# A change to a kernel

A Trainium2 kernel in Tile. Each change is traced through the code before it is run; then its result is given, and at the end why.

## The inputs

From the reference program:

~~~python
D_MODEL = 1024
BATCH = 1
SEQ = 1024
DEPTH = 1
CTX_LEN = 256
GRID_W = 64
W_LRU = 1024
LRU_HEADS = 16
LRU_HEAD_DIM = W_LRU // LRU_HEADS
CONV_W = 4
LRU_C = 8.0
W_FFT = 512
FFT_GROUPS = 4
FFT_GROUP_DIM = W_FFT // FFT_GROUPS
W_POOL = 512
POOL_WINDOWS = (2, 4, 8, 16)
POOL_GROUPS = len(POOL_WINDOWS)
POOL_GROUP_DIM = W_POOL // POOL_GROUPS
N_BRANCH = 3
IN_COLS = 2 * W_LRU + 2 * W_FFT + 2 * W_POOL + N_BRANCH * D_MODEL
SPLIT_POINTS = tuple(int(v) for v in np.cumsum([W_LRU, W_LRU, W_FFT, W_FFT, W_POOL, W_POOL]))
RMS_EPS = 1e-6
POS_BASE = 10000.0
kernel_name = "hybrid_rglru_fourier_pool_dit"
_first_inputs = setup_inputs
_narrow_inputs = setup_inputs
~~~

The reference program's inputs, by name, type and shape:

~~~text
x: float32 [1, 1024, 1024]
c: float32 [1, 1024]
ctx: float32 [1, 256, 1024]
c_ctx: float32 [1024]
norm_g: float32 [1, 1024]
ada_w: float32 [1, 1024, 3072]
ada_b: float32 [1, 3072]
w_in: float32 [1, 1024, 7168]
conv_w: float32 [1, 4, 1024]
conv_b: float32 [1, 1024]
lru_wa: float32 [1, 2, 16, 64, 64]
lru_ba: float32 [1, 2, 1024]
lru_wx: float32 [1, 2, 16, 64, 64]
lru_bx: float32 [1, 2, 1024]
lru_lam: float32 [1, 2, 1024]
fft_w: float32 [1, 4, 128, 128]
pool_w: float32 [1, 4, 128, 128]
pool_scale: float32 [1, 512]
proj_a: float32 [1, 1024, 1024]
proj_b: float32 [1, 512, 1024]
proj_c: float32 [1, 512, 1024]
w_out: float32 [1, 1024, 1024]
final_g: float32 [1024]
~~~

## The kernel

This version passes the check below. Parts that the changes do not touch are left out, as marked.

~~~python
from contextlib import ExitStack
import concourse.bass as bass
import concourse.tile as tile
from concourse import mybir
from concourse._compat import with_exitstack
F32 = mybir.dt.float32
F32R = mybir.dt.float32r
AF = mybir.ActivationFunctionType
ALU = mybir.AluOpType
D = 1024
T = 1024
TC = 256
NK = 8
HALF = 512
EPS = 1e-6
WINS = (2, 4, 8, 16)
O_NG, O_AB, O_CW, O_CB, O_BA, O_BX, O_LAM, O_PS = 0, 8, 32, 64, 72, 88, 104, 120
N_SMALL = 124
B_ULRU, B_ZLRU, B_UF, B_ZF, B_UP, B_ZP, B_G = 0, 8, 16, 20, 24, 28, 32
@with_exitstack
def tile_hybrid_mixer(
    ctx: ExitStack,
    tc: tile.TileContext,
    xT: bass.AP,
    cT: bass.AP,
    cc: bass.AP,
    ada: bass.AP,
    w_in: bass.AP,
    bdw: bass.AP,
# ... lines 30 to 45 left out
):
    nc = tc.nc
    V, S, G, PE, SP = nc.vector, nc.scalar, nc.gpsimd, nc.tensor, nc.sync
    const = ctx.enter_context(tc.tile_pool(name="const", bufs=1))
    p4 = ctx.enter_context(tc.tile_pool(name="p4", bufs=37))
    p5 = ctx.enter_context(tc.tile_pool(name="p5", bufs=9))
    p2 = ctx.enter_context(tc.tile_pool(name="p2", bufs=4))
    p1 = ctx.enter_context(tc.tile_pool(name="p1", bufs=2))
    pacc = ctx.enter_context(tc.tile_pool(name="pacc", bufs=3, space=bass.MemoryType.PSUM))
    psm = ctx.enter_context(tc.tile_pool(name="psm", bufs=2, space=bass.MemoryType.PSUM))
    def f4(name, shape=(128, 1024)):
        return p4.tile(list(shape), F32, tag="t4", name=name)
    def f5(name, n=1280):
        return p5.tile([128, n], F32, tag="t5", name=name)
    def f2(name, shape=(128, 512)):
        return p2.tile(list(shape), F32, tag="t2", name=name)
    def r4(name, shape=(128, 1024)):
        return p4.tile(list(shape), F32R, tag="t4", name=name)
    def r5(name, n=1280):
        return p5.tile([128, n], F32R, tag="t5", name=name)
    def r2(name, shape=(128, 512)):
        return p2.tile(list(shape), F32R, tag="t2", name=name)
    def acc(name):
        return pacc.tile([128, 1024], F32, tag="acc", name=name)
    def sm(name):
        return psm.tile([128, 512], F32, tag="sm", name=name)
    def f(t):
        return t.bitcast(F32)
    def act(o, i, func=AF.Identity, **kw):
        S.activation(out=o, in_=i, func=func, **kw)
    def tt(o, a, b, op):
        V.tensor_tensor(o, a, b, op=op)
    def stt(o, a, s, b, op0, op1, **kw):
        V.scalar_tensor_tensor(o, a, s, b, op0=op0, op1=op1, **kw)
    def dump(name, ap):
        if dbg is not None and name in dbg:
            SP.dma_start(out=dbg[name], in_=ap)
    def split(hi, lo, src, eng="act", low="dve"):
        if eng == "act":
            S.copy(hi, src)
        elif eng == "pool":
            G.tensor_scalar(hi, src, 1.0, 0.0, op0=ALU.mult, op1=ALU.add)
        else:
            V.tensor_copy(hi, src)
        (G if low == "pool" else V).tensor_tensor(lo, src, f(hi), op=ALU.subtract)
    class Weight:
        def __init__(self, name, src, shape=(128, NK, 128), two=False):
            self.name, self.shape, self.two = name, shape, two
            self.raw = (f2 if two else f4)(name + "_f", shape)
            SP.dma_start(out=self.raw, in_=src)
        def mk(self):
            mk = r2 if self.two else r4
            self.hi, self.lo = mk(self.name + "_h", self.shape), mk(self.name + "_l", self.shape)
            return self.hi
        def low(self):
            tt(self.lo, self.raw, f(self.hi), ALU.subtract)
            self.raw = None
        def ready(self, eng="act", low="dve"):
            if self.raw is not None:
                self.mk()
                split(self.hi, self.lo, self.raw, eng, low)
                self.raw = None
            return self
    class Queue:
        AHEAD = 2
        def __init__(self, items):
            self.items, self.made, self.pos = items, [], 0
        def load(self, n):
            while len(self.made) < min(n, len(self.items)):
                key, src, shape, two = self.items[len(self.made)]
                self.made.append((key, Weight(key, src, shape, two)))
        def start(self):
            self.load(self.AHEAD)
        def get(self, key):
            for k, w in self.made:
                if k == key:
                    return w
            raise KeyError(key)
        def take(self, key, eng="act", ahead=1):
            assert self.items[self.pos][0] == key, (key, self.items[self.pos][0])
            self.load(self.pos + 1 + max(self.AHEAD, ahead))
            w = self.made[self.pos][1].ready(eng)
            for n in range(ahead):
                if self.pos + 1 + n < len(self.made):
                    self.made[self.pos + 1 + n][1].ready(eng)
            self.made[self.pos] = (key, None)
            self.pos += 1
            return w
    def mm3(o, pairs, first=True, last=True):
        n = len(pairs)
        for i, (wh, wl, xh, xl) in enumerate(pairs):
            PE.matmul(out=o, lhsT=wl, rhs=xh, start=first and i == 0, stop=False)
            PE.matmul(out=o, lhsT=wh, rhs=xl, start=False, stop=False)
            PE.matmul(out=o, lhsT=wh, rhs=xh, start=False, stop=last and i == n - 1)
    sml = const.tile([128, N_SMALL], F32, name="sml")
    pos = const.tile([128, 320], F32, name="pos")
    ones = const.tile([128, 128], F32, name="ones")
    edge = const.tile([128, 26], F32, name="edge")
    eps = const.tile([128, 1], F32, name="eps")
    sc = const.tile([128, 160], F32, name="sc")
    b1 = sc[:, 0:8]
    gsc = [sc[:, 8:16], sc[:, 16:24]]
    shc = [sc[:, 24:32], sc[:, 32:40]]
    gtc = sc[:, 40:48]
    c8 = sc[:, 48:64]
    c4 = sc[:, 64:80]
    tmp = [sc[:, 80 + 16 * i:96 + 16 * i] for i in range(4)]
    rss = sc[:, 144:160]
    hh = [None] * NK
    hl = [None] * NK
    ch = [None] * 2
    cl = [None] * 2
    def hs(k, h):
        sl = slice(h * HALF, (h + 1) * HALF)
        return hh[k][:, sl], hl[k][:, sl]
    def proj_half(o, w, h, ks=range(NK), **kw):
        mm3(o[:, h * HALF:(h + 1) * HALF],
            [(w.hi[:, k, :], w.lo[:, k, :]) + hs(k, h) for k in ks], **kw)
    def in_block(b):
        return w_in[b]
    KK = (128, NK, 128)
    def item(key):
# ... lines 168 to 170 left out
                return key, in_block(b + int(key[-1])), KK, False
        n = int(key[-1])
        if key[:-1] == "bd":
            return key, bdw[n], (128, 4, 128), True
        if key[:-1] == "pa":
            return key, pa[n], KK, False
        if key[:-1] == "pb":
            return key, pb[n], (128, 4, 128), True
        return key, pc[n], KK, False
    seq = ("u1 z2 z3 z4 bd0 g0 bd1 u2 z5 bd2 u3 z6 bd3 u4 z7 bd4 u5 g1 bd5 u6 g2 bd6 u7 g3 bd7 g4 "
           "g5 pa0 pa1 g6 pa2 g7 pa3 pa4 pa5 pa6 pa7 "
           "UF0 UF1 ZF0 UF2 ZF1 UF3 ZF2 UP3 ZF3 UP2 UP1 UP0 ZP3 ZP2 ZP1 ZP0 "
           "h0 pb0 h1 pb1 h2 pb2 h3 pb3 h4 pb4 h5 pb5 h6 pb6 h7 pb7 i0 i1 i2 i3 i4 i5 i6 i7 "
           "pc0 pc1 pc2 pc3").split()
    queue = Queue([item(k) for k in seq])
    with tc.manual_schedule():
        later = []
        def flush():
            todo = later[:]
            later.clear()
            for t in todo:
                t()
        V.memset(eps, EPS)
        warm = p2.tile([128, 512], F32, tag="t2", name="warm")
        G.memset(warm, 0.5)
        G.memset(ones, 1.0)
        act(rss[:, 0:1], eps, AF.Exp)
        SP.dma_start(out=sml, in_=small)
        SP.dma_start(out=pos, in_=k_pos)
        xt = [f4(f"x{k}") for k in range(NK)]
        ada_t = {}
        def load_ada(k):
            for n in (8 + k, k):
                ada_t[n] = f5(f"ada{n}", 1024) if n in (14, 15) else f4(f"ada{n}")
                SP.dma_start(out=ada_t[n], in_=ada[n])
        sb = [f5("sb0", 1024), f5("sb1", 1024)]
        wt = {}
        for k in range(NK):
            SP.dma_start(out=xt[k], in_=xT[k])
        SP.dma_start(out=sb[0], in_=cc[0:1, :].to_broadcast([128, 1024]))
        load_ada(0)
        wt["u0"] = Weight("wu0", in_block(B_ULRU))
        load_ada(1)
        wt["z0"] = Weight("wz0", in_block(B_ZLRU))
        load_ada(2)
        wt["z1"] = Weight("wz1", in_block(B_ZLRU + 1))
        load_ada(3)
        SP.dma_start(out=sb[1], in_=cc[1:2, :].to_broadcast([128, 1024]))
        load_ada(4)
        cx = []
        def add_pos(k, h0=0, h1=2):
            n = HALF // 64
            v = xt[k][:, h0 * HALF:h1 * HALF].rearrange("p (r c) -> p r c", c=64)
            m = (h1 - h0) * n
            if k < 4:
                e = pos[:, k * 16 + h0 * n:k * 16 + h1 * n].unsqueeze(2).to_broadcast([128, m, 64])
            else:
                e = pos[:, 64 + (k - 4) * 64:64 + (k - 3) * 64].unsqueeze(1).to_broadcast([128, m, 64])
            V.tensor_tensor(v, v, e, op=ALU.add)
        rstd = f5("rstd", 1024)
        junk = f5("junk", 1024)
        junkg = [f5("junkg0", 1024), f5("junkg1", 1024)]
        pre_ps = acc("warm")
        H = [slice(0, HALF), slice(HALF, T)]
        FULL = slice(0, T)
        def warm_up(n):
            for _ in range(n):
                PE.matmul(out=pre_ps[:, 0:512], lhsT=warm[:, 0:128], rhs=warm, start=True, stop=True)
        def rstd_part(vs, pss):
            for v, ps in zip(vs, pss):
                act(v, ps, AF.Ln, scale=1.0 / D, bias=eps)
            for v in vs:
                act(v, v, AF.Exp, scale=-0.5)
        def dot_v(t, v, dst):
            stt(junk, t, 1.0, sb[v], ALU.mult, ALU.mult, accum_out=dst)
        def dot_g(t, v, dst):
            G.tensor_tensor(junkg[0], t, sb[v], op=ALU.mult)
            j = junkg[0]
            later.append(lambda: act(j, j, accum_out=dst))
            junkg.reverse()
        def fix(k, v):
            stt(gsc[v][:, k:k + 1], gsc[v][:, k:k + 1], b1[:, k:k + 1], sml[:, O_NG + k:O_NG + k + 1],
                ALU.add, ALU.mult)
            tt(shc[v][:, k:k + 1], shc[v][:, k:k + 1], sml[:, O_AB + k:O_AB + k + 1], ALU.add)
        def mod(k):
            dot_v(ada_t[8 + k], 0, gsc[0][:, k:k + 1])
            dot_v(ada_t[k], 0, shc[0][:, k:k + 1])
            fix(k, 0)
        def xr(k, sl, eng):
            eng.tensor_tensor(xt[k][:, sl], xt[k][:, sl], rstd[:, sl], op=ALU.mult)
        def h_hi(k, sl):
            v = xt[k][:, sl]
            act(hh[k][:, sl], v, bias=shc[0][:, k:k + 1], scale=gsc[0][:, k:k + 1])
            act(v, v, bias=shc[0][:, k:k + 1], scale=gsc[0][:, k:k + 1])
        def h_lo(k, sl):
            tt(hl[k][:, sl], xt[k][:, sl], f(hh[k])[:, sl], ALU.subtract)
        def wave(k, names):
            for n in range(3):
                for nm in names:
                    w, o = wt[nm], pacc_t[nm]
                    for h in range(2):
                        PE.matmul(out=o[:, H[h]], lhsT=(w.lo if n == 1 else w.hi)[:, k, :], rhs=hs(k, h)[n // 2],
                                  start=k == 0 and n == 0, stop=k == NK - 1 and n == 2)
        def new_h(k):
            hh[k], hl[k] = r4(f"hh{k}"), r4(f"hl{k}")
        def ctx_dot(m, eng):
            k, is_sh = m // 2, m % 2
            eng(ada_t.pop(k if is_sh else 8 + k), 1, (shc if is_sh else gsc)[1][:, k:k + 1])
        lam = sml[:, O_LAM:O_LAM + 16]
        t0, t1, t2, t3 = tmp
        def decay():
            V.tensor_scalar(t0, lam, -1.0, 0.0, op0=ALU.mult, op1=ALU.add)
            tt(t1, t0, lam, ALU.min)
            act(t1, t1, AF.Exp)
            V.tensor_scalar(t0, t0, 0.0, 0.0, op0=ALU.max, op1=ALU.add)
            V.tensor_scalar(t2, t1, 2.0, 0.0, op0=ALU.add, op1=ALU.add)
            V.reciprocal(t2, t2)
            tt(t1, t1, t2, ALU.mult)
            tt(t2, t1, t1, ALU.mult)
            V.tensor_scalar(t3, t2, 1.0 / 15, 0.0, op0=ALU.mult, op1=ALU.add)
            for n in (13, 11, 9, 7, 5, 3):
                stt(t3, t3, 1.0 / n, t2, ALU.add, ALU.mult)
            stt(t3, t3, 1.0, t1, ALU.add, ALU.mult)
            stt(t0, t3, 2.0, t0, ALU.mult, ALU.add)
            V.tensor_scalar(c8, t0, -8.0, 0.0, op0=ALU.mult, op1=ALU.add)
            V.tensor_scalar(c4, t0, 4.0, 0.0, op0=ALU.mult, op1=ALU.add)
        decay()
        V.tensor_scalar(b1, sml[:, O_AB + 8:O_AB + 16], 1.0, 0.0, op0=ALU.add, op1=ALU.add)
        act(rss[:, 0:1], eps, AF.Silu)
        ps = [sm("ss0"), sm("ss1")]
        warm_up(9)
        sq = {}
        def sum_sq(k, h):
            PE.matmul(out=ps[h], lhsT=ones, rhs=sq[k][:, H[h]], start=k == 0, stop=k == NK - 1)
        for k in range(NK):
            sq[k] = f4(f"sq{k}")
            if k == NK - 1:
                for h in range(2):
                    add_pos(k, h, h + 1)
                    act(sq[k][:, H[h]], xt[k][:, H[h]], AF.Square)
                    sum_sq(k, h)
                break
            add_pos(k)
            act(sq[k], xt[k], AF.Square)
            if k in (3, 5):
                G.tensor_tensor(sq[k], sq[k], sq[k - 1], op=ALU.add)
            for n in {0: (0,), 1: (1,), 6: (3, 6, 5)}.get(k, ()):
                for h in range(2):
                    sum_sq(n, h)
        act(sb[0], sb[0], AF.Silu)
        act(rss[:, 0:1], eps, AF.Ln)
        mod(0)
        V.tensor_copy(wt["u0"].mk(), wt["u0"].raw)
        wt["u0"].low()
        mod(1)
        rstd_part([rstd[:, H[0]], rstd[:, H[1]]], ps)
        warm_up(5)
        new_h(0)
        wt["z0"].ready("pool", "pool")
        for h in range(2):
            xr(0, H[h], V)
            h_hi(0, H[h])
        xr(1, FULL, V)
        xr(2, FULL, G)
        wt["z1"].ready("pool", "pool")
        for k in range(3, NK):
            xr(k, FULL, G)
        for h in range(2):
            h_lo(0, H[h])
        pacc_t = {"u0": acc("u0"), "z0": acc("z0"), "z1": acc("z1")}
        wave(0, ("u0", "z0"))
        new_h(1)
        h_hi(1, FULL)
        mod(2)
        h_lo(1, FULL)
        wave(1, ("u0", "z0"))
        wave(0, ("z1",))
        wave(1, ("z1",))
        act(sb[1], sb[1], AF.Silu)
        load_ada(5)
        dots = list(range(16))
        for k in range(2, NK):
            if k + 4 < NK:
                load_ada(k + 4)
            if k == 4:
                for i in range(2):
                    cx.append(f4(f"cx{i}", (128, 4, TC)))
                    SP.dma_start(out=cx[i], in_=cT[i])
            if k == 5:
                queue.start()
            if k == 7:
                queue.get("u1").ready()
            new_h(k)
            h_hi(k, FULL)
            if k < NK - 1:
                mod(k + 1)
            h_lo(k, FULL)
            if k >= 4:
                flush()
                ctx_dot(dots.pop(0), dot_g)
                if k % 2:
                    ctx_dot(dots.pop(0), dot_v)
            if k < NK - 1:
                wave(k, ("u0", "z0", "z1"))
            else:
                for nm in ("z0", "z1", "u0"):
                    wave(k, (nm,))
        for nm in ("z0", "z1"):
            wt.pop(nm)
        def ctx_norm():
            psc = sm("ssc")
            for i in range(2):
                sq = junk if i == 0 else junkg[0]
                act(sq, cx[i].rearrange("p k t -> p (k t)"), AF.Square)
                for k in range(4):
                    PE.matmul(out=psc[:, 0:TC], lhsT=ones, rhs=sq[:, k * TC:(k + 1) * TC],
                              start=i == 0 and k == 0, stop=i == 1 and k == 3)
            rc = rstd[:, 0:TC]
            rstd_part([rc], [psc[:, 0:TC]])
            for k in range(NK):
                fix(k, 1)
            for i in range(2):
                ch[i], cl[i] = r4(f"ch{i}", (128, 4, TC)), r4(f"cl{i}", (128, 4, TC))
                for k in range(4):
                    kk = 4 * i + k
                    v = cx[i][:, k, :]
                    stt(v, v, gsc[1][:, kk:kk + 1], rc, ALU.mult, ALU.mult)
                    act(ch[i][:, k, :], v, bias=shc[1][:, kk:kk + 1])
                    stt(cl[i][:, k, :], v, shc[1][:, kk:kk + 1], f(ch[i])[:, k, :], ALU.add, ALU.subtract)
        A = {}
        def U(j, eng="pool"):
            w = wt[f"u{j}"] = queue.take(f"u{j}", eng, ahead=2)
            pacc_t[f"u{j}"] = acc(f"u{j}")
            for h in range(2):
                proj_half(pacc_t[f"u{j}"], w, h)
        def C(j):
            w = wt.pop(f"u{j}")
            o = pacc_t[f"c{j}"] = sm(f"c{j}")
            mm3(o[:, 0:TC], [(w.hi[:, k, :], w.lo[:, k, :], ch[k // 4][:, k % 4, :], cl[k // 4][:, k % 4, :])
                             for k in range(NK)])
        def Z(j, eng="pool"):
            w = queue.take(f"z{j}", eng)
            pacc_t[f"z{j}"] = acc(f"z{j}")
            for h in range(2):
                proj_half(pacc_t[f"z{j}"], w, h)
        def ZA(j):
            A["sz", j] = f4(f"sz{j}")
            act(A["sz", j], pacc_t.pop(f"z{j}"), AF.Silu)
        def conv(j, o, ps, n):
            cw = lambda i: sml[:, O_CW + i * 8 + j:O_CW + i * 8 + j + 1]
            act(o, ps[:, 0:n], bias=sml[:, O_CB + j:O_CB + j + 1], scale=cw(2))
            stt(o[:, 2:n], ps[:, 0:n - 2], cw(0), o[:, 2:n], ALU.mult, ALU.add)
            stt(o[:, 1:n], ps[:, 0:n - 1], cw(1), o[:, 1:n], ALU.mult, ALU.add)
            stt(o[:, 0:n - 1], ps[:, 1:n], cw(3), o[:, 0:n - 1], ALU.mult, ALU.add)
        def CVL(j):
            xc = A["xc", j] = f5(f"xc{j}")
            conv(j, xc[:, TC:], pacc_t.pop(f"u{j}"), T)
        def CVC(j):
            xc = A["xc", j]
            conv(j, xc[:, 0:TC], pacc_t.pop(f"c{j}"), TC)
            xh, xl = A["xh", j], A["xl", j] = r5(f"xh{j}"), r5(f"xl{j}")
            split(xh, xl, xc, "dve")
        def CV(j):
            CVL(j)
            CVC(j)
        def BD(j):
            w = queue.take(f"bd{j}", "pool", ahead=2 if j == 7 else 1)
            xh, xl = A.pop(("xh", j)), A.pop(("xl", j))
            small_ps = None
            for m, (dr, kind) in enumerate(((0, "r"), (0, "i"), (1, "r"), (1, "i"))):
                o = acc(f"bd{j}_{m}")
                if m % 2 == 0:
                    small_ps = sm(f"bdc{j}_{m}")
                oc = small_ps[:, (m % 2) * TC:(m % 2 + 1) * TC]
                for lo, hi, dst in ((TC, TC + HALF, o[:, 0:HALF]), (TC + HALF, TC + T, o[:, HALF:T]), (0, TC, oc)):
                    mm3(dst, [(w.hi[:, m, :], w.lo[:, m, :], xh[:, lo:hi], xl[:, lo:hi])])
                g = A[kind, j, dr] = f5(f"{kind}{j}_{dr}")
                bcol = (O_BA if kind == "r" else O_BX) + dr * 8 + j
                bias = sml[:, bcol:bcol + 1]
                lat = g[:, TC:] if dr == 0 else g[:, 0:T]
                cxt = g[:, 0:TC] if dr == 0 else g[:, T:]
                act(lat, o, AF.Sigmoid, bias=bias)
                act(cxt, oc, AF.Sigmoid, bias=bias)
        def IX(j):
            xc = A.pop(("xc", j))
            i0, i1 = A["i", j, 0], A["i", j, 1]
            G.tensor_tensor(i0, i0, xc, op=ALU.mult)
            G.tensor_tensor(i1[:, 0:T], i1[:, 0:T], xc[:, TC:], op=ALU.mult)
            G.tensor_tensor(i1[:, T:], i1[:, T:], xc[:, 0:TC], op=ALU.mult)
        def EXP(j):
            for dr in range(2):
                a = A["a", j, dr] = f5(f"a{j}_{dr}")
                r = A["r", j, dr]
                act(a, r, AF.Exp, scale=c8[:, dr * 8 + j:dr * 8 + j + 1])
                act(r, r, AF.Tanh, scale=c4[:, dr * 8 + j:dr * 8 + j + 1])
        def SQ(j):
            for dr in range(2):
                r = A["r", j, dr]
                act(r, r, AF.Sqrt)
        def BB(j, dr):
            a, r, i = A["a", j, dr], A["r", j, dr], A["i", j, dr]
            stt(r, a, 1.0, r, ALU.add, ALU.mult)
            tt(r, r, i, ALU.mult)
        def SCAN(j, dr):
            a, b, o = A.pop(("a", j, dr)), A.pop(("r", j, dr)), A["i", j, dr]
            if dr:
                a, b, o = a[:, ::-1], b[:, ::-1], o[:, ::-1]
            V.tensor_tensor_scan(o, a, b, 0.0, op0=ALU.mult, op1=ALU.add)
        def Y(j):
            y = A["y", j] = f4(f"y{j}")
            tt(y, A.pop(("i", j, 0))[:, TC:], A.pop(("i", j, 1))[:, 0:T], ALU.add)
            tt(y, y, A.pop(("sz", j)), ALU.mult)
        gate = {}
        def gate_evac(b, d):
            def e(o):
                gate[b, d] = f5(f"g{b}_{d}", 1024) if b == 0 and d >= 5 else f4(f"g{b}_{d}")
                act(gate[b, d], o, AF.Sigmoid)
            return e
        def P(key, evac, eng="act"):
            w = queue.take(key, eng)
            o = acc(key)
            for h in range(2):
                proj_half(o, w, h)
            flush()
            evac(o)
        ZA(0)
        U(1, "act")
        ZA(1)
        for _ in range(3):
            ctx_dot(dots.pop(), dot_v)
        CVL(0)
        Z(2, "act")
        flush()
        while dots:
            if len(dots) % 3 == 2:
                ctx_dot(dots.pop(0), dot_g)
            else:
                ctx_dot(dots.pop(), dot_v)
        flush()
        ctx_norm()
        ZA(2)
        Z(3)
        CVL(1)
        ZA(3)
        C(0)
        C(1)
        CVC(0)
        Z(4)
        CVC(1)
        BD(0)
        EXP(0)
        IX(0)
        SQ(0)
        P("g0", gate_evac(0, 0), "pool")
        BB(0, 0)
        BB(0, 1)
        SCAN(0, 0)
        SCAN(0, 1)
        Y(0)
        BD(1)
        for j in range(2, 8):
            EXP(j - 1)
            IX(j - 1)
            SQ(j - 1)
            U(j)
            BB(j - 1, 0)
            SCAN(j - 1, 0)
            C(j)
            CV(j)
            if j < 6:
                ZA(j + 2)
            BB(j - 1, 1)
            SCAN(j - 1, 1)
            if j < 5:
                Z(j + 3)
            else:
                P(f"g{j - 4}", gate_evac(0, j - 4), "pool")
            Y(j - 1)
            BD(j)
        yh, yl = [None] * 8, [None] * 8
        def ysplit(j):
            yl[j] = r4(f"yl{j}")
            yh[j] = r4(f"yh{j}") if j < 2 else r5(f"yh{j}", 1024)
            split(yh[j], yl[j], A.pop(("y", j)))
        EXP(7)
        IX(7)
        ysplit(0)
        SQ(7)
        ysplit(1)
        P("g4", gate_evac(0, 4))
        BB(7, 0)
        SCAN(7, 0)
        BB(7, 1)
        later.extend([lambda: ysplit(2), lambda: ysplit(3)])
        P("g5", gate_evac(0, 5))
        SCAN(7, 1)
        Y(7)
        for j in range(4, 8):
            ysplit(j)
        dump("y", f(yl[0]))
        def PA(d):
            w = queue.take(f"pa{d}")
            o = acc(f"pa{d}")
            for h in range(2):
                sl = slice(h * HALF, (h + 1) * HALF)
                mm3(o[:, sl], [(w.hi[:, k, :], w.lo[:, k, :], yh[k][:, sl], yl[k][:, sl]) for k in range(NK)])
            g = gate[0, d]
            tt(g, g, o, ALU.mult)
        def mod_gate(k):
            t = f5(f"adg{k}", 1024)
            SP.dma_start(out=t, in_=ada[16 + k])
            return t
        for key in "pa0 pa1 g6 pa2 g7 pa3 pa4 pa5 pa6 pa7".split():
            if key[0] == "g":
                P(key, gate_evac(0, int(key[1])))
            else:
                PA(int(key[2]))
        macc = [gate.pop((0, d)) for d in range(8)]
        dump("m0", macc[0])
        tabs = {}
        TW = (774, 1024, 512)
        def load_tabs():
            off = 0
            for n, wd in enumerate(TW):
                lo = f4(f"tf{n}", (128, wd))
                SP.dma_start(out=lo, in_=k_tab[:, off:off + wd])
                tabs[n] = lo
                off += wd
        def split_tabs():
            for n, wd in enumerate(TW):
                raw = tabs[n]
                tabs[n] = (r5(f"th{n}", wd), r5(f"tl{n}", wd))
                split(*tabs[n], raw)
        def table(cls, b):
            if cls == 0:
                n, sl = 0, slice(b * 258, (b + 1) * 258)
            elif cls < 3:
                n, sl = 1, slice((cls - 1) * 512 + b * 256, (cls - 1) * 512 + (b + 1) * 256)
            else:
                n, sl = 2, slice(b * 256, (b + 1) * 256)
            return tabs[n][0][:, sl], tabs[n][1][:, sl]
        pq = {}
        def group_dft():
            cg = f4("cg", (128, 256))
            SP.dma_start(out=cg, in_=k_mat[:, 256:512])
            fw = f4("fw", (128, 512))
            SP.dma_start(out=fw, in_=gw[:, 0, :, :].rearrange("p g o -> p (g o)"))
            pq["h"], pq["l"] = [], []
            for n in range(2):
                ps = sm(f"pq{n}")
                PE.matmul(out=ps, lhsT=cg[:, n * 128:(n + 1) * 128], rhs=fw, start=True, stop=True)
                hi, lo = r2(f"pqh{n}"), r2(f"pql{n}")
                split(hi, lo, ps)
                pq["h"].append(hi)
                pq["l"].append(lo)
        ff = {}
        def u_evac(g):
            def e(o):
                u = f4(f"uf{g}")
                S.copy(u, o)
                ue, uo = f4(f"ue{g}"), f4(f"uo{g}")
                tt(ue[:, 1:512], u[:, 1:512], u[:, 1023:512:-1], ALU.add)
                V.tensor_copy(ue[:, 0:513:512], u[:, 0:513:512])
                tt(uo[:, 1:512], u[:, 1:512], u[:, 1023:512:-1], ALU.subtract)
                w = f4(f"fo{g}")
                tt(w[:, 0:256], ue[:, 0:256], ue[:, 512:256:-1], ALU.add)
                tt(w[:, 256:512], ue[:, 0:256], ue[:, 512:256:-1], ALU.subtract)
                tt(w[:, 513:768], uo[:, 1:256], uo[:, 511:256:-1], ALU.subtract)
                V.memset(w[:, 512:513], 0.0)
                tt(w[:, 769:1024], uo[:, 1:256], uo[:, 511:256:-1], ALU.add)
                V.tensor_copy(w[:, 768:769], uo[:, 256:257])
                fh, fl = r4(f"fh{g}"), r4(f"fl{g}")
                ex = p1.tile([128, 2, 128], F32R, tag="t1", name=f"ex{g}")
                xf = p1.tile([128, 128], F32, tag="t1b", name=f"xf{g}")
                V.memset(xf, 0.0)
                V.tensor_copy(xf[:, 0:1], ue[:, 256:257])
                split(ex[:, 0, :], ex[:, 1, :], xf, "dve")
                split(fh, fl, w)
                ff["f", g] = (fh, fl, ex)
            return e
        def S1(g):
            fh, fl, ex = ff.pop(("f", g))
            o, o2 = acc(f"s1_{g}"), sm(f"s1e_{g}")
            for b in range(8):
                n = b // 4
# ... lines 656 to 658 left out
            mm3(o2[:, 0:128], [(ex[:, 0, :], ex[:, 1, :], pq["h"][0][:, g * 128:(g + 1) * 128],
                                pq["l"][0][:, g * 128:(g + 1) * 128])])
            ah, al = r4(f"ah{g}"), r4(f"al{g}")
            split(ah, al, o)
            xe = p1.tile([128, 2, 128], F32R, tag="t1", name=f"xe{g}")
# ... lines 664 to 666 left out
        def S2(g):
            ah, al, xe = ff.pop(("a", g))
            o, o2 = acc(f"s2_{g}"), sm(f"s2e_{g}")
            for cls, dst in ((0, o2[:, 0:258]), (1, o[:, 512:768]), (2, o[:, 0:256]), (3, o[:, 256:512])):
                prs = []
# ... lines 672 to 676 left out
                mm3(dst, prs)
            c = f4(f"cs{g}")
            S.copy(c[:, 0:513:2], o2[:, 0:257])
            S.copy(c[:, 1:512:2], o[:, 512:768])
            sv = o[:, 0:512].rearrange("p (e k) -> p k e", e=2)
            y = yb[g] = f4(f"yb{g}")
            tt(y[:, 0:512].rearrange("p (k e) -> p k e", e=2), c[:, 0:512].rearrange("p (k e) -> p k e", e=2), sv,
               ALU.subtract)
            cv = c[:, 0:512].rearrange("p (k e) -> p k e", e=2)
            tt(cv, cv, sv, ALU.add)
            z = A.pop(("szf", g))
            tt(y[:, 0:512], y[:, 0:512], z[:, 0:512], ALU.mult)
            tt(y[:, 512:1024], c[:, 512:0:-1], z[:, 512:1024], ALU.mult)
        def z_evac(nm, g):
            def e(o):
                A[nm, g] = f4(f"{nm}{g}")
                act(A[nm, g], o, AF.Silu)
            return e
        pw = {}
        def load_poolw():
            raw = f4("pwf", (128, 512))
            SP.dma_start(out=raw, in_=gw[:, 1, :, :].rearrange("p g o -> p (g o)"))
            pw["h"], pw["l"] = r4("pwh", (128, 512)), r4("pwl", (128, 512))
            split(pw["h"], pw["l"], raw)
        def pool_evac(g):
            def e(o):
                w = WINS[g]
                hw = w // 2
                new = f4 if g == 3 else lambda nm: f5(nm, 1024)
                u = new(f"up{g}")
                S.copy(u, o)
                sf = p1.tile([128, 16], F32, tag="t1", name=f"sf{g}")
                if hw > 1:
                    V.tensor_tensor_scan(sf[:, 0:w][:, ::-1], ones[:, 0:w], u[:, T - w:T][:, ::-1], 0.0,
                                         op0=ALU.mult, op1=ALU.add)
                cur = u
# ... lines 713 to 719 left out
                def tail():
                    q = new(f"pp{g}")
                    eo = hw - 1
                    tt(q[:, 0:hw], cur[:, hw - 1:w - 1], edge[:, eo:eo + hw], ALU.mult)
                    tt(q[:, 0:hw], q[:, 0:hw], u[:, 0:hw], ALU.subtract)
                    stt(q[:, hw:T - hw + 1], cur[:, w - 1:T], 1.0 / w, u[:, hw:T - hw + 1], ALU.mult, ALU.subtract)
                    if hw > 1:
                        ro = 15 + sum(x // 2 - 1 for x in WINS[:g])
                        tt(q[:, T - hw + 1:T], sf[:, 1:hw], edge[:, ro:ro + hw - 1], ALU.mult)
                        tt(q[:, T - hw + 1:T], q[:, T - hw + 1:T], u[:, T - hw + 1:T], ALU.subtract)
                    ff["p", g] = (r4(f"ph{g}"), r4(f"pl{g}"))
                    split(*ff["p", g], q)
# ... lines 732 to 734 left out
        def MP(g):
            ph, pl = ff.pop(("p", g))
            o = acc(f"mp{g}")
            sl = slice(g * 128, (g + 1) * 128)
            for h in range(2):
                hs_ = slice(h * HALF, (h + 1) * HALF)
                mm3(o[:, hs_], [(pw["h"][:, sl], pw["l"][:, sl], ph[:, hs_], pl[:, hs_])])
            yc[g] = A.pop(("szp", g))
            y = yc[g]
            stt(y, o, sml[:, O_PS + g:O_PS + g + 1], y, ALU.mult, ALU.mult)
# ... lines 745 to 747 left out
        for key in ("UF0 UF1 s10 ZF0 s20 UF2 s11 ZF1 s21 UF3 s12 ZF2 s22 UP3 s13 ZF3 s23 UP2 UP1 UP0 ZP3 mp3 "
                    "ZP2 mp2 ZP1 mp1 ZP0 mp0").split():
# ... lines 750 to 761 left out
        def bsplit(ys):
            r = []
            for g in range(4):
                h, l = r5(f"bh{g}", 1024), r4(f"bl{g}")
                split(h, l, ys[g])
                ys[g] = None
                r.append((h, l))
            return r
        def PB(w, ys, o, g0=0):
            for h in range(2):
                sl = slice(h * HALF, (h + 1) * HALF)
                mm3(o[:, sl], [(w.hi[:, g0 + g, :], w.lo[:, g0 + g, :], ys[g][0][:, sl],
                                ys[g][1][:, sl]) for g in range(4)])
        sbg = f5("sbg", 1024)
        SP.dma_start(out=sbg, in_=cc[0:1, :].to_broadcast([128, 1024]))
        ident = p1.tile([128, 128], F32, tag="t1", name="ident")
# ... lines 778 to 796 left out
        for h in range(2):
            ps = sm(f"gt{h}")
            for i in range(4):
                d = 4 * h + i
                dg = p1.tile([128, 128], F32, tag="t1b", name=f"dg{d}")
# ... lines 802 to 805 left out
        def load_wo(k):
            wol[k] = f4(f"wof{k}")
            SP.dma_start(out=wol[k], in_=wo[k])
        def prep_wo(k):
            raw = wol[k]
            woh[k], wol[k] = r4(f"woh{k}"), r4(f"wol{k}")
            split(woh[k], wol[k], raw)
        mh, ml = [None] * 8, [None] * 8
        def msplit(d):
            m = macc[d]
            macc[d] = None
            mh[d], ml[d] = r4(f"mh{d}"), r4(f"ml{d}")
            split(mh[d], ml[d], m)
        def scale_wo(k):
            G.tensor_tensor(wol[k], wol[k], gtb, op=ALU.mult)
# ... lines 821 to 844 left out
        def load_res(i):
            xp[i] = f5(f"xr{i}", 1024)
            er = f2(f"er{i}")
            SP.dma_start(out=xp[i], in_=xn[i * 128:(i + 1) * 128, :])
            for r in range(2):
                SP.dma_start(out=er[r * 64:(r + 1) * 64, :],
                             in_=k_row[2 * i + r:2 * i + r + 1, :].to_broadcast([64, 512]))
            G.tensor_tensor(xp[i][:, 0:512], xp[i][:, 0:512], er, op=ALU.add)
            G.tensor_tensor(xp[i][:, 512:1024], xp[i][:, 512:1024], colt, op=ALU.add)
# ... lines 854 to 856 left out
        def WO(i, ks, first, last):
            if first:
                po[i] = acc(f"o{i}")
            for h in range(2):
                sl = slice(h * HALF, (h + 1) * HALF)
                mm3(po[i][:, sl], [(mh[k][:, i * 128:(i + 1) * 128], ml[k][:, i * 128:(i + 1) * 128],
                                    woh[k][:, sl], wol[k][:, sl]) for k in ks], first=first, last=last)
# ... lines 864 to 893 left out
    def emb(n):
        ang = np.arange(n, dtype=f32)[:, None] * omega[None, :]
        return np.concatenate([np.sin(ang), np.cos(ang)], axis=-1).astype(f32)
# ... lines 897 to 924 left out
    x, cx = a["x"][0], a["ctx"][0]
# ... lines 926 to 951 left out
_NAMES = ["xT", "cT", "cc", "ada", "w_in", "bdw", "gw", "pa", "pb", "pc", "wo", "small", "fg", "xn", "k_pos", "k_mat",
          "k_tab", "k_edge", "k_row", "k_col"]
def kernel(**inputs):
# ... lines 955 to 958 left out
    for name, a in zip(_NAMES, _layout(inputs)):
        arrays[f"in_{name}"] = a
        args.append(nc.dram_tensor(f"in_{name}", a.shape, mybir.dt.from_np(a.dtype), kind="ExternalInput").ap())
    args.append(nc.dram_tensor("out", (T, D), F32, kind="ExternalOutput").ap())
# ... lines 963 to 967 left out
~~~

## The check

Each version is built for the chip and then run in the instruction-level simulator with its race detector on. The run must end, and the outputs must be finite and agree with the reference within bounds. A version can fail by a data race, a semaphore race, a deadlock, NaN or inf, wrong values, a read of memory that it has not written, or a refusal by the build. The simulator fills memory that was never written with NaN and refuses most reads of bytes that still belong to an earlier tile. Tile gives a tile its slot at its first write; tiles of one tag take their slots in the order in which the code first writes them, while other ready work may be reordered; a deadlock over slots is found when the kernel is built.

## Change 1, to the kernel above

~~~diff
--- before.py
+++ after.py
@@ -121,13 +121,13 @@
                 if k == key:
                     return w
             raise KeyError(key)
-        def take(self, key, eng="act", ahead=1):
+        def take(self, key, eng="act", ahead=1, low="dve"):
             assert self.items[self.pos][0] == key, (key, self.items[self.pos][0])
             self.load(self.pos + 1 + max(self.AHEAD, ahead))
-            w = self.made[self.pos][1].ready(eng)
+            w = self.made[self.pos][1].ready(eng, low)
             for n in range(ahead):
                 if self.pos + 1 + n < len(self.made):
-                    self.made[self.pos + 1 + n][1].ready(eng)
+                    self.made[self.pos + 1 + n][1].ready(eng, low)
             self.made[self.pos] = (key, None)
             self.pos += 1
             return w
@@ -177,7 +177,7 @@
         if key[:-1] == "pb":
             return key, pb[n], (128, 4, 128), True
         return key, pc[n], KK, False
-    seq = ("u1 z2 z3 z4 bd0 g0 bd1 u2 z5 bd2 u3 z6 bd3 u4 z7 bd4 u5 g1 bd5 u6 g2 bd6 u7 g3 bd7 g4 "
+    seq = ("u1 z2 z3 bd0 z4 g0 bd1 u2 z5 bd2 u3 z6 bd3 u4 z7 bd4 u5 g1 bd5 u6 g2 bd6 u7 g3 bd7 g4 "
            "g5 pa0 pa1 g6 pa2 g7 pa3 pa4 pa5 pa6 pa7 "
            "UF0 UF1 ZF0 UF2 ZF1 UF3 ZF2 UP3 ZF3 UP2 UP1 UP0 ZP3 ZP2 ZP1 ZP0 "
            "h0 pb0 h1 pb1 h2 pb2 h3 pb3 h4 pb4 h5 pb5 h6 pb6 h7 pb7 i0 i1 i2 i3 i4 i5 i6 i7 "
@@ -262,8 +262,8 @@
             v = xt[k][:, sl]
             act(hh[k][:, sl], v, bias=shc[0][:, k:k + 1], scale=gsc[0][:, k:k + 1])
             act(v, v, bias=shc[0][:, k:k + 1], scale=gsc[0][:, k:k + 1])
-        def h_lo(k, sl):
-            tt(hl[k][:, sl], xt[k][:, sl], f(hh[k])[:, sl], ALU.subtract)
+        def h_lo(k, sl, eng):
+            eng.tensor_tensor(hl[k][:, sl], xt[k][:, sl], f(hh[k])[:, sl], op=ALU.subtract)
         def wave(k, names):
             for n in range(3):
                 for nm in names:
@@ -336,13 +336,13 @@
         for k in range(3, NK):
             xr(k, FULL, G)
         for h in range(2):
-            h_lo(0, H[h])
+            h_lo(0, H[h], V)
         pacc_t = {"u0": acc("u0"), "z0": acc("z0"), "z1": acc("z1")}
         wave(0, ("u0", "z0"))
         new_h(1)
         h_hi(1, FULL)
         mod(2)
-        h_lo(1, FULL)
+        h_lo(1, FULL, V)
         wave(1, ("u0", "z0"))
         wave(0, ("z1",))
         wave(1, ("z1",))
@@ -356,19 +356,16 @@
                 for i in range(2):
                     cx.append(f4(f"cx{i}", (128, 4, TC)))
                     SP.dma_start(out=cx[i], in_=cT[i])
-            if k == 5:
                 queue.start()
-            if k == 7:
-                queue.get("u1").ready()
             new_h(k)
             h_hi(k, FULL)
             if k < NK - 1:
                 mod(k + 1)
-            h_lo(k, FULL)
-            if k >= 4:
-                flush()
-                ctx_dot(dots.pop(0), dot_g)
-                if k % 2:
+            h_lo(k, FULL, V if k < 6 else G)
+            if k == 5:
+                queue.get("u1").ready("pool", "pool")
+            if k == 7:
+                for _ in range(6):
                     ctx_dot(dots.pop(0), dot_v)
             if k < NK - 1:
                 wave(k, ("u0", "z0", "z1"))
@@ -377,29 +374,26 @@
                     wave(k, (nm,))
         for nm in ("z0", "z1"):
             wt.pop(nm)
-        def ctx_norm():
-            psc = sm("ssc")
+        psc = sm("ssc")
+        rc = rstd[:, 0:TC]
+        def ctx_sum():
+            sq = [junkg[0], junkg[1]]
             for i in range(2):
-                sq = junk if i == 0 else junkg[0]
-                act(sq, cx[i].rearrange("p k t -> p (k t)"), AF.Square)
+                act(sq[i], cx[i].rearrange("p k t -> p (k t)"), AF.Square)
                 for k in range(4):
-                    PE.matmul(out=psc[:, 0:TC], lhsT=ones, rhs=sq[:, k * TC:(k + 1) * TC],
+                    PE.matmul(out=psc[:, 0:TC], lhsT=ones, rhs=sq[i][:, k * TC:(k + 1) * TC],
                               start=i == 0 and k == 0, stop=i == 1 and k == 3)
-            rc = rstd[:, 0:TC]
-            rstd_part([rc], [psc[:, 0:TC]])
-            for k in range(NK):
-                fix(k, 1)
-            for i in range(2):
-                ch[i], cl[i] = r4(f"ch{i}", (128, 4, TC)), r4(f"cl{i}", (128, 4, TC))
-                for k in range(4):
-                    kk = 4 * i + k
-                    v = cx[i][:, k, :]
-                    stt(v, v, gsc[1][:, kk:kk + 1], rc, ALU.mult, ALU.mult)
-                    act(ch[i][:, k, :], v, bias=shc[1][:, kk:kk + 1])
-                    stt(cl[i][:, k, :], v, shc[1][:, kk:kk + 1], f(ch[i])[:, k, :], ALU.add, ALU.subtract)
+        def ctx_scale(k):
+            fix(k, 1)
+            v = cx[k // 4][:, k % 4, :]
+            stt(v, v, gsc[1][:, k:k + 1], rc, ALU.mult, ALU.mult)
+            act(ch[k // 4][:, k % 4, :], v, bias=shc[1][:, k:k + 1])
+        def ctx_low(k):
+            v = cx[k // 4][:, k % 4, :]
+            stt(cl[k // 4][:, k % 4, :], v, shc[1][:, k:k + 1], f(ch[k // 4])[:, k % 4, :], ALU.add, ALU.subtract)
         A = {}
-        def U(j, eng="pool"):
-            w = wt[f"u{j}"] = queue.take(f"u{j}", eng, ahead=2)
+        def U(j, eng="pool", low="dve"):
+            w = wt[f"u{j}"] = queue.take(f"u{j}", eng, 2, low)
             pacc_t[f"u{j}"] = acc(f"u{j}")
             for h in range(2):
                 proj_half(pacc_t[f"u{j}"], w, h)
@@ -416,18 +410,26 @@
         def ZA(j):
             A["sz", j] = f4(f"sz{j}")
             act(A["sz", j], pacc_t.pop(f"z{j}"), AF.Silu)
-        def conv(j, o, ps, n):
+        def conv_center(j, o, ps, n):
+            act(o, ps[:, 0:n], bias=sml[:, O_CB + j:O_CB + j + 1], scale=sml[:, O_CW + 16 + j:O_CW + 17 + j])
+        def conv_taps(j, o, ps, n):
             cw = lambda i: sml[:, O_CW + i * 8 + j:O_CW + i * 8 + j + 1]
-            act(o, ps[:, 0:n], bias=sml[:, O_CB + j:O_CB + j + 1], scale=cw(2))
             stt(o[:, 2:n], ps[:, 0:n - 2], cw(0), o[:, 2:n], ALU.mult, ALU.add)
             stt(o[:, 1:n], ps[:, 0:n - 1], cw(1), o[:, 1:n], ALU.mult, ALU.add)
             stt(o[:, 0:n - 1], ps[:, 1:n], cw(3), o[:, 0:n - 1], ALU.mult, ALU.add)
+        def CVL0(j):
+            A["xc", j] = f5(f"xc{j}")
+            conv_center(j, A["xc", j][:, TC:], pacc_t[f"u{j}"], T)
+        def CVL1(j):
+            conv_taps(j, A["xc", j][:, TC:], pacc_t.pop(f"u{j}"), T)
         def CVL(j):
-            xc = A["xc", j] = f5(f"xc{j}")
-            conv(j, xc[:, TC:], pacc_t.pop(f"u{j}"), T)
+            CVL0(j)
+            CVL1(j)
         def CVC(j):
             xc = A["xc", j]
-            conv(j, xc[:, 0:TC], pacc_t.pop(f"c{j}"), TC)
+            ps = pacc_t.pop(f"c{j}")
+            conv_center(j, xc[:, 0:TC], ps, TC)
+            conv_taps(j, xc[:, 0:TC], ps, TC)
             xh, xl = A["xh", j], A["xl", j] = r5(f"xh{j}"), r5(f"xl{j}")
             split(xh, xl, xc, "dve")
         def CV(j):
@@ -493,39 +495,44 @@
                 proj_half(o, w, h)
             flush()
             evac(o)
+        ctx_sum()
         ZA(0)
-        U(1, "act")
+        rstd_part([rc], [psc[:, 0:TC]])
+        U(1, "pool", "pool")
         ZA(1)
+        CVL0(0)
         for _ in range(3):
-            ctx_dot(dots.pop(), dot_v)
-        CVL(0)
-        Z(2, "act")
+            ctx_dot(dots.pop(), dot_g)
         flush()
+        ch[:] = [r4(f"ch{i}", (128, 4, TC)) for i in range(2)]
+        cl[:] = [r4(f"cl{i}", (128, 4, TC)) for i in range(2)]
         while dots:
-            if len(dots) % 3 == 2:
-                ctx_dot(dots.pop(0), dot_g)
-            else:
-                ctx_dot(dots.pop(), dot_v)
-        flush()
-        ctx_norm()
-        ZA(2)
-        Z(3)
-        CVL(1)
-        ZA(3)
+            ctx_dot(dots.pop(0), dot_v)
+        for k in range(NK):
+            ctx_scale(k)
+            if k:
+                ctx_low(k - 1)
+        ctx_low(NK - 1)
+        Z(2)
+        CVL1(0)
         C(0)
         C(1)
+        ZA(2)
         CVC(0)
-        Z(4)
-        CVC(1)
+        CVL(1)
+        Z(3)
         BD(0)
+        ZA(3)
         EXP(0)
         IX(0)
         SQ(0)
+        Z(4)
+        CVC(1)
+        BB(0, 0)
+        SCAN(0, 0)
+        BB(0, 1)
+        SCAN(0, 1)
         P("g0", gate_evac(0, 0), "pool")
-        BB(0, 0)
-        BB(0, 1)
-        SCAN(0, 0)
-        SCAN(0, 1)
         Y(0)
         BD(1)
         for j in range(2, 8):
~~~

### Trace

1. The hunks in order.
 - `take`: a new argument `low`, handed to `ready`.
 - `seq`: `bd0` moves ahead of `z4`.
 - `h_lo`: an engine argument; V for k below 6 in the loop, G for 6 and 7 (tag t4 writes).
 - Loop k=2..7: `queue.start()` moves from k=5 to k=4; `u1` is made ready at k=5 on G instead of at k=7; the context dots at k=4..7 (four `dot_g`, two `dot_v`) become six `dot_v` at k=7.
 - `ctx_norm` becomes `ctx_sum`, `ctx_scale`, `ctx_low`; `psc` and `rc` move out; squares go to junkg0 and junkg1.
 - `conv` becomes `conv_center` and `conv_taps`; `CVL` becomes `CVL0` and `CVL1`.
 - The opening sequence is reordered: three `dot_g`, then seven `dot_v`, then scaling; `BD(0)` before `Z(4)` and `CVC(1)`.

2. Queue order. The calls take u1, z2, z3, bd0, z4, g0, bd1, then u2, z5, bd2. The new `seq` reads the same, so the assert holds. `U` passes `queue.take(f"u{j}", eng, 2, low)`, which fits the signature. G splits only SBUF tiles here, so no PSUM operand reaches GpSimd.

3. PSUM tag acc, 3 slots. u0, z0, z1 hold them at the end of the waves. `ZA(0)` precedes u1, `ZA(1)` precedes z2, and `CVL1(0)` and `ZA(2)` precede z3. In `BD(0)` z3 keeps one slot and the four bd tiles alternate over the other two, each freed by its Sigmoid. `ZA(3)` frees z3 before z4.

4. PSUM tag sm, 2 slots. ssc, c0, c1 follow ss0, ss1; the Ln in `rstd_part` frees ssc before c1. Now c1 stays live through `BD(0)`. Does bdc0_2 need c1's slot? Slots come from a free pool: hh0 outlives far more than 37 later t4 tiles in the passing kernel, which a fixed ring would not allow. bdc0_0 takes c0's slot and bdc0_2 takes bdc0_0's after its Sigmoids, so this place closes.

5. Tag t5, 9 slots. At `CVL0(0)`: sb1, rstd, junk, junkg0, junkg1, ada14, ada15 make 7, and xc0 is the eighth. xh0, xl0 come after the dots and scaling, whose last reads free slots. At `CVC(1)`: xc1, two r, two i, two a make 7, and xh1, xl1 make 9. xc0 went with `IX(0)` earlier, so it fits.

6. Tag t4, 37 slots, in the k loop. Live at the top of pass k: xt[k..7]; 2k of hh/hl; six of the u0, z0, z1 halves; f4 ada tiles (14, since ada14 and ada15 are t5); two cx; queue raws.
 Old code, k=5: 3+10+6+13+2+2 = 36; hh5 makes 37 and hl5 would be the 38th. That disagrees with a passing 37. The resolution lies in `ctx_dot(dots.pop(0), dot_g)` at k=5: its reader of the ada tile is on G, which is not behind `h_lo(5)` on V. junkg1 and sb1 are ready, so G finishes it and frees a slot. Old k=7 is likewise one over (1+14+6+10+2, plus u1's two halves and z2's raw, is 36; hh7 37, hl7 38) and is relieved by the `dot_g` of k=7.

7. The same count after the change. k=4: 4+8+6+14+2+2 = 36, hh4 37, hl4 38. No context dot has been written yet, so no ada tile has been released. `h_lo(4)` itself is the last reader of xt4, so xt4 cannot free the slot for hl4. If a last reader could hand its slot on, k=5 would still begin at 3+10+6+14+2+2 = 37, with hh5 the 38th.
 k=7 would reach 1+14+6+14+2+3 = 40 before hh7 and hl7, that is 42 in all.

8. Which instruction could release a slot in place of the old `dot_g`? The ada tiles' next readers are the six `dot_v` at k=7, on V, written after `h_lo(4)` and `h_lo(5)`, also on V. The three `dot_g` are on G behind `h_lo(6)`, `h_lo(7)` and `queue.get("u1").ready("pool", "pool")`, which itself needs two t4 slots. The u0, z0, z1 halves are freed only by the last waves or later, which need hh7 and hl7. The cx tiles and the z2 raw are read after the loop. So with each engine in written order, as `tc.manual_schedule()` suggests, V waits for a slot that only later V or G work can free: a cycle. Only hoisting the later `dot_v` ahead of the blocked `h_lo` on the same queue would escape it, and `tc.manual_schedule()` keeps the written order.

9. Correction to the reading of `dot_g` as harmless. It does `j = junkg[0]`, defers `act(j, j, accum_out=dst)`, and reverses the list. The new loop calls it three times before `flush()`: m=15 writes J0, m=14 writes J1, m=13 writes J0 again. At the flush the first act sums J0, which now holds product 13, into `shc[1][:, 7:8]`. Tile orders accesses as written, so this is no race: context shift column 7 gets column 6's dot product. The old opening had exactly two `dot_g` per flush (at lengths 5 and 2 of seven), so no reuse. If the build gets through, the context's last 128 features carry a wrong shift into `C(j)` and the scans: finite and wrong.

10. Remaining places. Dots: six (0..5), three (15, 14, 13) and seven (6..12) cover 16 once each, and every ada key exists. `ch[:]` and `cl[:]` fill lists before `C(0)` reads them. `ctx_scale(k)` writes `ch` before `ctx_low(k)`. Its `fix(7, 1)` follows all dots. `rc` is written before the first scale. `conv_center` uses `O_CW + 16 + j`, equal to the old `cw(2)`, and PSUM u0 stays live until `CVL1(0)`.

11. Weighing. Two faults stand. The t4 shortage (up to 42 wanted against 37, with the old G-side releases removed) would be met first, when the kernel is built. The junkg reuse gives wrong values on every schedule but needs a finished build. The forecast is a slot deadlock, with wrong values as the next likeliest result.

Verdict before the run: it deadlocks (chance of passing: 4 in 100).

### Result

The version deadlocked.

~~~text
DeadlockException: Deadlock detected!
Tile hl4_386 (needed by I-393, InstTensorTensor from kernel.py::266) is waiting for a slot of tag 't4' of pool 'p4' (bufs=37); all of that tag's slots are held by ada0_112, ada10_122, ada11_128, ada12_133, ada13_311, ada1_118, ada2_124, ada3_130, ada4_135, ada5_313, ada6_317, ada7_348, ada8_110, ada9_116, cx0_377, cx1_379, hh0_237, hh1_277, hh2_319, hh3_350, hh4_385, hl0_238, hl1_278, hl2_320, hl3_351, u1_f_381, wu0_h_220, wu0_l_221, wz0_h_239, wz0_l_240, wz1_h_251, wz1_l_252, x4_95, x5_96, x6_97, x7_98, z2_f_383.
If the tiles on a line above must be live at the same time, raise bufs= for their tag or give some of them another tag.
  line 970, in kernel: with tile.TileContext(nc) as tc:
~~~

## Trying a fix

Steps 7 and 8 found this: at k=4 hh4 is the 37th holder of tag t4, and hl4_386 waits behind ada0 to ada13 because their six `dot_v` stand at k=7. Releases must precede each `h_lo`. Step 9's third `dot_g` overwriting junkg[0] is mended too.

~~~diff
--- before.py
+++ after.py
@@ -362,10 +362,10 @@
             if k < NK - 1:
                 mod(k + 1)
+            if k >= 4:
+                for _ in range(2 if k < 6 else 1):
+                    ctx_dot(dots.pop(0), dot_v)
             h_lo(k, FULL, V if k < 6 else G)
             if k == 5:
                 queue.get("u1").ready("pool", "pool")
-            if k == 7:
-                for _ in range(6):
-                    ctx_dot(dots.pop(0), dot_v)
             if k < NK - 1:
                 wave(k, ("u0", "z0", "z1"))
@@ -504,5 +504,5 @@
         for _ in range(3):
             ctx_dot(dots.pop(), dot_g)
-        flush()
+            flush()
         ch[:] = [r4(f"ch{i}", (128, 4, TC)) for i in range(2)]
         cl[:] = [r4(f"cl{i}", (128, 4, TC)) for i in range(2)]
~~~

Two dots at k=4 and 5 and one at k=6 and 7 run ahead of `h_lo`. In written order t4 holds 36 at hl4, 35 at hl5, 36 at u1's low half, hl6 and hl7, and at most 36 again through `ZA(1)`. Flushing after each `dot_g` reads junkg[0] before its reuse. The six moved dots keep their numbers 0 to 5. What remains is a hidden fault in the reordered opening, where tag t5 reaches nine; the counts traced there fit. Chance of passing: 86 in 100.

The patched version passed the check.

The run confirms that the patched version builds and passes; it was not run on a chip. The patch cures the slot fault and gives up the grouping of the six dots at k=7. "their six `dot_v`" is too wide: those six read only `ada8`, `ada0`, `ada9`, `ada1`, `ada10` and `ada2`. No run tested the moved `flush()` alone. "Releases must precede each `h_lo`" is too strict: a release may also stand after it on an engine that is not held up by it, as the `dot_g` on G did before the change. Leaving `queue.start()` at k == 5 would mend `hl4` too, but not alone: with the dots at k=7, the pass k=5 would then hold 3+10+6+14+2+2 = 37 before `hh5`.

## Why change 1 failed

A tile waits at its first write for a slot. When every holder can be freed only by work queued behind that write, the wait never ends; the message and the code give this rule. Before the change `hl4` was the 36th tile, because `queue.start()` ran one pass later, and the `dot_g` of k == 4 released `ada8` on G, not behind `h_lo(4)` on V.

On a chip. The build stops while the instructions are being ordered, so no program exists and nothing reaches a chip.

The trace in hindsight. One sentence of step 8 is too wide: the six `dot_v` at k == 7 are the next readers only of `ada8`, `ada0`, `ada9`, `ada1`, `ada10` and `ada2`. `ada6` and `ada7` are next read by `mod(6)` and `mod(7)`, and the other six by the `dot_v` after the loop. All of these are on V behind `h_lo(4)`, so the step's conclusion stands. Step 7 decided the case with its count for k=4. Step 8 rests on no later `dot_v` being hoisted past `h_lo(4)`; the message agrees with that. The k=7 figure of 42 was never reached in the build.

Step 9's second fault, three `dot_g` over two `junkg` buffers before one `flush()`, was never run by itself, so its wrong value stays unconfirmed by a result. The patched version flushes after each of the three, so each product is summed before its buffer is written again.

To carry over. When a change starts weight loads earlier or postpones the last readers of tiles sharing a tag, recount that tag's live tiles at each loop pass against `bufs`, and where the count passes `bufs`, check that some release sits neither behind the blocked write on its engine nor behind work on another engine that needs that write or a later slot of the tag.
